# A change to a kernel

A Trainium2 kernel in Tile. Each change is traced through the code before it is run; then its result is given, and at the end why.

## The inputs

From the reference program:

~~~python
D_MODEL = 1024
BATCH = 1
SEQ = 512
DEPTH = 1
RET_HEADS = 4
RET_HEAD_DIM = 128
ATT_HEADS = 4
ATT_HEAD_DIM = 128
IDX_HEADS = 8
IDX_DIM = 64
RET_WIDTH = RET_HEADS * RET_HEAD_DIM
ATT_WIDTH = ATT_HEADS * ATT_HEAD_DIM
MIX_WIDTH = RET_WIDTH + ATT_WIDTH
FFN_HIDDEN = -(-(8 * D_MODEL) // (3 * 256)) * 256
TOPK_MAX = 256
ROPE_THETA = 10000.0
RET_CHUNK = 128
IDX_BLOCK = 128
ATT_BLOCK = 32
LN_EPS = 1e-5
DEEPNORM_ALPHA = (2.0 * DEPTH) ** 0.25
DEEPNORM_BETA = (8.0 * DEPTH) ** -0.25
IN_SIZES = (RET_WIDTH, RET_WIDTH, RET_WIDTH, RET_WIDTH,
            ATT_WIDTH, ATT_WIDTH, ATT_WIDTH,
            IDX_HEADS * IDX_DIM, IDX_DIM, IDX_HEADS)
IN_COLS = sum(IN_SIZES)
IN_SPLITS = tuple(int(s) for s in np.cumsum(IN_SIZES)[:-1])
kernel_name = "hybrid_retention_dsa_deepnorm"
_drawn_inputs = setup_inputs
def setup_inputs(seed: int = 0) -> dict:
    key = jax.random.key(seed)
    ks = jax.random.split(key, 12)
    f32 = jnp.float32
    x = jax.random.normal(ks[0], (BATCH, SEQ, D_MODEL), f32)
    start = jax.random.randint(ks[1], (BATCH, 1), 0, 4096, dtype=jnp.int32)
    positions = (start + jnp.arange(SEQ, dtype=jnp.int32)[None, :]).astype(jnp.int32)
    w_in = jax.random.normal(ks[2], (DEPTH, D_MODEL, IN_COLS), f32) * D_MODEL ** -0.5
    ret_gn_gain = 1.0 + 0.02 * jax.random.normal(ks[3], (DEPTH, RET_WIDTH), f32)
    w_out = jax.random.normal(ks[4], (DEPTH, MIX_WIDTH, D_MODEL), f32) * (MIX_WIDTH ** -0.5 * DEEPNORM_BETA)
    ln_mix_gain = 1.0 + 0.02 * jax.random.normal(ks[5], (DEPTH, D_MODEL), f32)
    ln_mix_bias = 0.02 * jax.random.normal(ks[6], (DEPTH, D_MODEL), f32)
    w_gate_up = jax.random.normal(ks[7], (DEPTH, D_MODEL, 2 * FFN_HIDDEN), f32) * D_MODEL ** -0.5
    w_down = jax.random.normal(ks[8], (DEPTH, FFN_HIDDEN, D_MODEL), f32) * (FFN_HIDDEN ** -0.5 * DEEPNORM_BETA)
    ln_ffn_gain = 1.0 + 0.02 * jax.random.normal(ks[9], (DEPTH, D_MODEL), f32)
    ln_ffn_bias = 0.02 * jax.random.normal(ks[10], (DEPTH, D_MODEL), f32)
    return {"x": x, "positions": positions, "w_in": w_in, "ret_gn_gain": ret_gn_gain,
            "w_out": w_out, "ln_mix_gain": ln_mix_gain, "ln_mix_bias": ln_mix_bias,
            "w_gate_up": w_gate_up, "w_down": w_down,
            "ln_ffn_gain": ln_ffn_gain, "ln_ffn_bias": ln_ffn_bias}
def setup_inputs(seed=0):
    import zlib
    import numpy as np
    out = dict(_drawn_inputs(seed))
    spreads = {}
    factors = {}
    for name, (base, spread) in spreads.items():
        noise = np.random.default_rng([zlib.crc32(name.encode()), seed]).standard_normal(out[name].shape)
        drawn = base * np.exp(spread * noise) if base else spread * noise
        out[name] = __import__('jax').numpy.asarray(drawn.astype(out[name].dtype))
    for name, factor in factors.items():
        out[name] = (out[name] * factor).astype(out[name].dtype)
    return out
~~~

## The kernel

This version passes the check below.

~~~python
import math
from contextlib import ExitStack
import numpy as np
import concourse.bass as bass
import concourse.tile as tile
from concourse import mybir
from concourse._compat import with_exitstack
F32 = mybir.dt.float32
F32R = mybir.dt.float32r
I32 = mybir.dt.int32
AF = mybir.ActivationFunctionType
ALU = mybir.AluOpType
P = 128
S = 512
D = 1024
KT = D // P
NB = S // P
FH = 2816
NF = FH // P
HEADS = 4
IH = 8
TOPK = 128
EPS = 1e-5
ALPHA = 2.0 ** 0.25
ATT_SCALE = 128.0 ** -0.5
IDX_SCALE = (64.0 ** -0.5) * float(np.float32(8.0 ** -0.5))
MASKED = -3.0e38
TAKEN = -3.4e38
TAKEN_EDGE = -3.35e38
NEG = -1.0e30
MAGIC = 12582912.0
TWO_PI = 2.0 * math.pi
MANUAL = False
BIG = TWO_PI * 4096.0
def _parts(value, cuts):
    out, rest = [], value
    for c in cuts:
        q = math.floor(rest / 2.0 ** c) * 2.0 ** c
        out.append(q)
        rest -= q
    return out, rest
BIG_PARTS, BIG_REST = _parts(BIG, (8, 1, -6, -13, -20))
PI_PARTS, PI_REST = _parts(TWO_PI, (-9, -21))
BIG_TAIL = BIG - BIG_PARTS[0] - BIG_PARTS[1] - BIG_PARTS[2]
@with_exitstack
def hybrid_layer_kernel(ctx: ExitStack, tc: tile.TileContext, xT, x, pos, w0, wf, wt, wo,
                        wgu, wd, gng, lmg, lmb, lfg, lfb, ident_d, cols_d, masks_d, decay_d, out):
    nc = tc.nc
    V, A, G, T = nc.vector, nc.scalar, nc.gpsimd, nc.tensor
    const = ctx.enter_context(tc.tile_pool(name="const", bufs=1))
    big = ctx.enter_context(tc.tile_pool(name="big", bufs=1))
    wp = ctx.enter_context(tc.tile_pool(name="wp", bufs=3))
    tp = ctx.enter_context(tc.tile_pool(name="tp", bufs=14))
    sp = ctx.enter_context(tc.tile_pool(name="sp", bufs=6))
    if MANUAL:
        ctx.enter_context(tc.manual_schedule())
    psp = ctx.enter_context(tc.tile_pool(name="psp", bufs=4, space=bass.MemoryType.PSUM))
    def psd(name):
        return psp.tile([P, 512], F32, tag="d", name=name)
    def psu(name):
        return psp.tile([P, 512], F32, tag="u", name=name)
    def tmp(name, dt=F32):
        return tp.tile([P, 512], dt, tag="t", name=name)
    def unit(tag, name, dt=F32):
        return big.tile([P, 4, S], dt, tag=tag, name=name)
    def dma(dst, src):
        nc.sync.dma_start(dst, src)
    def row(v, n):
        return bass.AP(tensor=v.tensor, offset=v.offset, ap=[[0, P], [1, n]])
    def split(eng_lo, hi, lo, src):
        A.copy(hi, src)
        eng_lo.tensor_tensor(lo, src, hi.bitcast(F32), op=ALU.subtract)
    def mm3(acc, lh, ll, rh, rl, first, last):
        T.matmul(acc, lhsT=lh, rhs=rh, start=first, stop=False)
        T.matmul(acc, lhsT=lh, rhs=rl, start=False, stop=False)
        T.matmul(acc, lhsT=ll, rhs=rh, start=False, stop=last)
    xh2 = [unit(f"X{i}", f"xh{i}", F32R) for i in range(2)]
    xl2 = [unit(f"X{2 + i}", f"xl{i}", F32R) for i in range(2)]
    xh = [xh2[kt // 4][:, kt % 4] for kt in range(KT)]
    xl = [xl2[kt // 4][:, kt % 4] for kt in range(KT)]
    cols = const.tile([P, 4], F32, name="cols")
    pos_i = tp.tile([P, S], I32, tag="t", name="pos_i")
    w0r, xr = [], []
    for kt in range(KT):
        r = wp.tile([P, 640], F32, tag="raw", name=f"w0r{kt}")
        q = tmp(f"xr{kt}")
        nc.scalar.dma_start(q, xT[kt]) if kt == 0 else dma(q, xT[kt])
        dma(r, w0[kt])
        w0r.append(r)
        xr.append(q)
        if kt == 1:
            dma(cols, cols_d)
            dma(pos_i, row(pos, S))
    ident = const.tile([P, P], F32, name="ident")
    masks = const.tile([P, 2, P], F32, name="masks")
    dma(ident, ident_d)
    dma(masks, masks_d)
    tables = unit("s7", "tables")
    CT, ST, CI, SI = (tables[:, i] for i in range(4))
    def rotary_tables():
        ang = tmp("ang")
        rr = tmp("rr")
        hh = tmp("hh")
        kk = tmp("kk")
        V.tensor_copy(rr, pos_i)
        V.tensor_scalar(ang, rr, cols[:, 0:1], None, op0=ALU.mult)
        V.tensor_scalar(hh, ang, 1.0 / BIG, MAGIC, op0=ALU.mult, op1=ALU.add)
        V.tensor_scalar(hh, hh, MAGIC, None, op0=ALU.subtract)
        def sub_mul(dst, mult, const_, src):
            V.scalar_tensor_tensor(dst, in0=mult, scalar=-const_, in1=src, op0=ALU.mult, op1=ALU.add)
        for c in BIG_PARTS[:3]:
            sub_mul(ang, hh, c, ang)
        sub_mul(rr, hh, BIG_TAIL, ang)
        V.tensor_scalar(kk, rr, 1.0 / TWO_PI, MAGIC, op0=ALU.mult, op1=ALU.add)
        V.tensor_scalar(kk, kk, MAGIC, None, op0=ALU.subtract)
        sub_mul(ang, kk, PI_PARTS[0], ang)
        sub_mul(ang, hh, BIG_PARTS[3], ang)
        sub_mul(ang, hh, BIG_PARTS[4], ang)
        sub_mul(ang, kk, PI_PARTS[1], ang)
        sub_mul(ang, hh, BIG_REST, ang)
        sub_mul(ang, kk, PI_REST, ang)
        V.tensor_scalar(kk, ang, 1.0 / TWO_PI, MAGIC, op0=ALU.mult, op1=ALU.add)
        V.tensor_scalar(kk, kk, MAGIC, None, op0=ALU.subtract)
        sub_mul(ang, kk, TWO_PI, ang)
        A.activation(ST, ang, AF.Sin, scale=cols[:, 1:2])
        A.activation(rr, ang, AF.Abs)
        A.activation(CT, rr, AF.Sin, scale=-1.0, bias=cols[:, 2:3])
        for q in range(4):
            nc.scalar.dma_start(CI[32 * q:32 * q + 32], CT[0:64:2])
            nc.scalar.dma_start(SI[32 * q:32 * q + 32], ST[64 * (q // 2):64 * (q // 2) + 64:2])
    acc0 = [psd(f"acc0_{i}") for i in range(4)] + [psu("acc0_4")]
    for kt in range(KT):
        wh = wp.tile([P, 640], F32R, tag="wh", name=f"w0h{kt}")
        wl = wp.tile([P, 640], F32R, tag="wl", name=f"w0l{kt}")
        if kt == 0:
            V.tensor_copy(wh, w0r[kt])
            A.copy(xh[kt], xr[kt])
            V.tensor_tensor(wl, w0r[kt], wh.bitcast(F32), op=ALU.subtract)
            G.tensor_tensor(xl[kt], xr[kt], xh[kt].bitcast(F32), op=ALU.subtract)
        else:
            split(V if kt % 2 else G, xh[kt], xl[kt], xr[kt])
            split(V, wh, wl, w0r[kt])
        if kt == 1:
            rotary_tables()
        for p, (a, b) in enumerate(((wh, xh), (wl, xh), (wh, xl))):
            for i in range(5):
                o = 0 if i == 0 else P
                T.matmul(acc0[i][:, o:], lhsT=a[:, i * P:i * P + P], rhs=b[kt][:, o:],
                         start=(kt == 0 and p == 0), stop=(kt == KT - 1 and p == 2))
    def rope(dst, src, ct, st, lo=0):
        t1 = tmp("rt1")
        t2 = tmp("rt2")
        n = slice(lo, S)
        V.tensor_tensor(t1[:, n], src[:, n], ct[:, n], op=ALU.mult)
        V.tensor_tensor(t2[0:64, n], src[64:128, n], st[64:128, n], op=ALU.mult)
        V.tensor_tensor(t2[64:128, n], src[0:64, n], st[0:64, n], op=ALU.mult)
        if dst is not None:
            G.tensor_tensor(dst, t1[:, n], t2[:, n], op=ALU.add)
        return t1, t2
    M = S - P
    qa = big.tile([P, 4, M], F32R, tag="s4", name="qa")
    qb = big.tile([P, 4, M], F32R, tag="s5", name="qb")
    ql = big.tile([P, 4, M], F32R, tag="s6", name="ql")
    kk3 = big.tile([P, 3, S], F32R, tag="s8", name="kk3")
    kh, kl = kk3[:, 0], (kk3[:, 1], kk3[:, 2])
    iwr = tmp("iwr")
    iw = const.tile([P, NB, IH], F32, name="iw")
    def index_rope():
        G.memset(kk3[:, 1:].bitcast(F32), 0.0)
        A.activation(iwr, acc0[0], AF.Copy, scale=IDX_SCALE)
        t1, t2 = rope(None, acc0[0], CI, SI)
        ks = tmp("ks")
        G.tensor_tensor(ks, t1, t2, op=ALU.add)
        for b in (0, 64):
            for i in range(2):
                d = slice(b + 32 * i, b + 32 * i + 32)
                s = slice(b, b + 32)
                A.copy(kh[d], ks[s])
            V.tensor_tensor(kl[0][s], ks[s], kh[s].bitcast(F32), op=ALU.subtract)
            V.tensor_tensor(kl[1][d], ks[s], kh[s].bitcast(F32), op=ALU.subtract)
        yield
        for i in range(4):
            qs = tmp("qs")
            rope(qs[:, P:], acc0[1 + i], CI, SI, P)
            A.copy(qa[:, i], qs[:, P:])
            A.copy(qb[:, i], qs[:, P:])
            G.tensor_tensor(ql[:, i], qs[:, P:], qa[:, i].bitcast(F32), op=ALU.subtract)
            yield
        nc.gpsimd.dma_start(qa[32:64].bitcast(F32), ql[0:32].bitcast(F32))
        nc.gpsimd.dma_start(qa[96:128].bitcast(F32), ql[64:96].bitcast(F32))
        nc.gpsimd.dma_start(qb[0:32].bitcast(F32), ql[32:64].bitcast(F32))
        nc.gpsimd.dma_start(qb[64:96].bitcast(F32), ql[96:128].bitcast(F32))
        iwp = psu("iwp")
        for j in range(1, NB):
            T.transpose(iwp[:, j * P:(j + 1) * P], iwr[:, j * P:(j + 1) * P], ident)
        A.copy(iw[:, 1:], iwp.rearrange("p (j c) -> p j c", c=P)[:, 1:, 32:32 + IH])
        yield
    stream = []
    for c in range(8):
        stream.append((wf[c], "GG"))
        if c == 7:
            stream += [(wt[1, i], "GG") for i in range(2)]
    stream += [(wt[g, i], "GG") for g in (2, 0) for i in range(2)]
    for pair in range(2):
        stream += [(wo[c], "VG") for c in range(4)]
    stream += [(wgu[f], "VV") for f in range(NF)]
    stream += [(wd[c], "VV") for c in range(NF // 2)]
    ready, taken, raws = [], [0], {}
    def prepare():
        k = len(ready)
        if k >= 2 * len(stream):
            return
        src, engs = stream[k // 2]
        if k % 2 == 0:
            raws[0] = wp.tile([P, 2, 1024], F32, tag="raw", name=f"raw{k // 2}")
            dma(raws[0], src)
        h = wp.tile([P, 1024], F32R, tag="wh", name=f"wh{k}")
        l = wp.tile([P, 1024], F32R, tag="wl", name=f"wl{k}")
        split(V if engs[k % 2] == "V" else G, h, l, raws[0][:, k % 2])
        ready.append((h, l))
    def weight(ahead=2):
        k = taken[0]
        taken[0] += 1
        while len(ready) < min(k + 1 + ahead, 2 * len(stream)):
            prepare()
        return ready[k]
    akT = unit("s0", "akT")
    aqT = unit("s1", "aqT")
    rkT = unit("s2", "rkT")
    rqT = unit("s3", "rqT")
    feats = [akT, aqT, rkT, rqT]
    gnb = const.tile([P, S], F32, name="gnb")
    dma(gnb, row(gng, S))
    def proj_feature(c):
        for i in range(2):
            h, l = weight()
            acc = psd(f"pf{c}_{i}")
            for kt in range(KT):
                cs = slice(kt * P, kt * P + P)
                mm3(acc, h[:, cs], l[:, cs], xh[kt], xl[kt], kt == 0, kt == KT - 1)
            rope(feats[c // 2][:, 2 * (c % 2) + i], acc, CT, ST)
            yield
    tok = {}
    def proj_token(g):
        tok[g] = unit(("s4", "s5", "s6")[g], ("av", "rv", "grg")[g])
        accs = [psd(f"pt{g}_{b}") for b in range(NB)]
        for c in range(4):
            h, l = weight()
            for b in range(NB):
                bs = slice(b * P, b * P + P)
                for k in range(2):
                    kt = 2 * c + k
                    ks = slice(k * S, k * S + S)
                    mm3(accs[b], xh[kt][:, bs], xl[kt][:, bs], h[:, ks], l[:, ks], kt == 0, kt == KT - 1)
                if c == 3:
                    if g == 2:
                        sg = tmp("sg")
                        A.activation(sg, accs[b], AF.Silu)
                        G.tensor_tensor(tok[g][:, b], sg, gnb, op=ALU.mult)
                    else:
                        A.copy(tok[g][:, b], accs[b])
            yield
    score = unit("s9", "score")
    def logits(j):
        n = (j + 1) * P
        acc = score[:, j]
        qs = slice((j - 1) * P, j * P)
        for h in range(IH):
            lp = psu(f"lg{j}_{h}")
            q = (qa, qb)[h % 2][:, h // 2, qs]
            T.matmul(lp[:, :n], lhsT=q, rhs=kh[:, :n], start=True, stop=False)
            T.matmul(lp[:, :n], lhsT=q, rhs=kl[h % 2][:, :n], start=False, stop=True)
            rl = tmp("rl")
            A.activation(rl[:, :n], lp[:, :n], AF.Relu)
            wcol = iw[:, j, h:h + 1]
            if h == 0:
                V.tensor_scalar(acc[:, :n], rl[:, :n], wcol, 0.0, op0=ALU.mult, op1=ALU.add)
            else:
                V.scalar_tensor_tensor(acc[:, :n], in0=rl[:, :n], scalar=wcol, in1=acc[:, :n], op0=ALU.mult, op1=ALU.add)
        d = slice(j * P, n)
        V.tensor_tensor(acc[:, d], acc[:, d], masks[:, 0], op=ALU.add)
    def topk(j):
        n = (j + 1) * P
        a = score[:, j, :n]
        for it in range(TOPK // 8):
            m8 = sp.tile([P, 8], F32, tag="m8", name="m8")
            V.max(m8, a)
            V.match_replace(out=a, in_to_replace=m8, in_values=a, imm_value=TAKEN)
            yield
        V.tensor_scalar(a, a, TAKEN_EDGE, NEG, op0=ALU.is_gt, op1=ALU.mult)
        yield
    def chain(*its):
        for it in its:
            yield from it
    def interleave(main, *sides):
        credit = [0.0] * len(sides)
        for _ in main:
            for i, (it, ratio) in enumerate(sides):
                credit[i] += ratio
                while credit[i] >= 1.0 and next(it, "end") != "end":
                    credit[i] -= 1.0
    def drain(it):
        for _ in it:
            pass
    half = const.tile([P, 4], F32, name="half")
    G.memset(half, -0.5)
    def rstd_of(var, n):
        e = sp.tile([P, 4], F32, tag="ve", name="ve")
        r = sp.tile([P, 4], F32, tag="rs", name="rs")
        V.tensor_scalar(e[:, :n], var, EPS, None, op0=ALU.add)
        G.tensor_tensor(r[:, :n], e[:, :n], half[:, :n], op=ALU.pow)
        return r
    mixt = {}
    def put_mix(g, b, src):
        bs = slice(b * P, b * P + P)
        s3 = src.rearrange("p (k c) -> p k c", c=P)
        mh, ml = mixt[g]
        A.copy(mh[:, :, bs], s3)
        V.tensor_tensor(ml[:, :, bs], s3, mh[:, :, bs].bitcast(F32), op=ALU.subtract)
    rt = {}
    def ret_score(b, h):
        sc = psu(f"rs{b}_{h}")
        n = (b + 1) * P
        for d in range(b + 1):
            j = b - d
            T.matmul(sc[:, d * P:(d + 1) * P], lhsT=rkT[:, h, j * P:(j + 1) * P],
                     rhs=rqT[:, h, b * P:(b + 1) * P], start=True, stop=True)
        st = tmp("rst")
        V.tensor_tensor(st[:, :n], sc[:, :n], rt["decay"][:, h, :n], op=ALU.mult)
        rt[b, h] = st
    def ret_inner(b, h):
        if h == 0:
            rt[b] = psu(f"ri{b}")
        hs = slice(h * P, h * P + P)
        for d in range(b + 1):
            T.matmul(rt[b][:, hs], lhsT=rt[b, h][:, d * P:(d + 1) * P], rhs=tok[1][:, b - d, hs],
                     start=(d == 0), stop=(d == b))
    def ret_norm(b):
        st = sp.tile([P, 4, 6], F32, tag="st", name="st")
        mv = sp.tile([P, 4, 2], F32, tag="mv", name="mv")
        for h in range(HEADS):
            V.bn_stats(st[:, h], rt[b][:, h * P:(h + 1) * P])
        for h in range(HEADS):
            V.bn_aggr(mv[:, h], st[:, h])
        r = rstd_of(mv[:, :, 1], 4)
        z = tmp("rz")
        for h in range(HEADS):
            hs = slice(h * P, h * P + P)
            V.tensor_scalar(z[:, hs], rt[b][:, hs], mv[:, h, 0:1], r[:, h:h + 1], op0=ALU.subtract, op1=ALU.mult)
        rt[b] = z
    def ret_gate(b):
        zz = tmp("rzz")
        V.tensor_tensor(zz, rt[b], tok[2][:, b], op=ALU.mult)
        zp = psu(f"rz{b}")
        for h in range(HEADS):
            hs = slice(h * P, h * P + P)
            T.transpose(zp[:, hs], zz[:, hs], ident)
        put_mix(0, b, zp)
    def retention():
        units = [(b, h) for b in range(NB) for h in range(HEADS)]
        for i in range(len(units) + 1):
            if i < len(units):
                ret_score(*units[i])
            if i >= 1:
                ret_inner(*units[i - 1])
                if units[i - 1][1] == HEADS - 1:
                    ret_norm(units[i - 1][0])
            yield
    at = {}
    def att_score(b, h):
        n = (b + 1) * P
        sc = psu(f"as{b}_{h}")
        T.matmul(sc[:, :n], lhsT=aqT[:, h, b * P:n], rhs=akT[:, h, :n], start=True, stop=True)
        bias = masks[:, 1] if b == 0 else score[:, b, :n]
        st = tmp("ast")
        mx = sp.tile([P, 4], F32, tag="mx", name="mx")
        V.tensor_tensor_reduce(out=st[:, :n], in0=sc[:, :n], in1=bias, scale=1.0, scalar=-3.0e38,
                               op0=ALU.add, op1=ALU.max, accum_out=mx[:, 0:1])
        V.tensor_scalar(mx[:, 1:2], mx[:, 0:1], -ATT_SCALE, None, op0=ALU.mult)
        e = tmp("ae")
        A.activation(e[:, :n], st[:, :n], AF.Exp, scale=ATT_SCALE, bias=mx[:, 1:2], accum_out=mx[:, 2:3])
        V.reciprocal(mx[:, 3:4], mx[:, 2:3])
        p = tmp("ap")
        V.tensor_scalar(p[:, :n], e[:, :n], mx[:, 3:4], None, op0=ALU.mult)
        at[b, h] = p
    def att_tr(b, h):
        n = (b + 1) * P
        pt = psu(f"apt{b}_{h}")
        for j in range(b + 1):
            js = slice(j * P, j * P + P)
            T.transpose(pt[:, js], at[b, h][:, js], ident)
        pts = tmp("apts")
        A.copy(pts[:, :n], pt[:, :n])
        at[b, h] = pts
    def att_pv(b, h):
        if h == 0:
            at[b] = psu(f"ao{b}")
        hs = slice(h * P, h * P + P)
        for j in range(b + 1):
            T.matmul(at[b][:, hs], lhsT=tok[0][:, j, hs], rhs=at[b, h][:, j * P:(j + 1) * P],
                     start=(j == 0), stop=(j == b))
        if h == HEADS - 1:
            put_mix(1, b, at[b])
    def scores(b):
        for h in range(HEADS):
            att_score(b, h)
    def values(b):
        for i in range(HEADS + 1):
            if i < HEADS:
                att_tr(b, i)
            if i >= 1:
                att_pv(b, i - 1)
    ir = index_rope()
    next(ir)
    interleave(chain(*[proj_feature(c) for c in range(4)]), (ir, 1.0))
    drain(ir)
    for j in range(1, NB):
        logits(j)
    tk = chain(topk(1), topk(2), topk(3))
    interleave(chain(*[proj_feature(c) for c in range(4, 8)], proj_token(1)), (tk, 3.0))
    rt["decay"] = unit("s7", "decay")
    dma(rt["decay"], decay_d)
    mixt[0] = unit("s8", "mrh", F32R), unit("s10", "mrl", F32R)
    rets = retention()
    interleave(proj_token(2), (tk, 3.0), (rets, 2.0))
    interleave(proj_token(0), (tk, 3.0), (rets, 2.3))
    drain(tk)
    drain(rets)
    mixt[1] = unit("X0", "mah", F32R), unit("X1", "mal", F32R)
    x1p = [big.tile([P, 2, D], F32, tag=f"X{2 + i}", name=f"x1_{i}") for i in range(2)]
    x1 = [x1p[b // 2][:, b % 2] for b in range(NB)]
    gb = big.tile([P, 2, D], F32, tag="s2", name="gbm")
    for b in range(NB):
        dma(x1[b], x[b * P:(b + 1) * P])
    for i, v in enumerate((lmg, lmb)):
        dma(gb[:, i], row(v, D))
    def norm(y, halves, g, store=None):
        st = sp.tile([P, 2, 6], F32, tag="lst", name="lst")
        mv = sp.tile([P, 2], F32, tag="lmv", name="lmv")
        for i in range(2):
            cs = slice(i * S, i * S + S)
            V.scalar_tensor_tensor(y[:, cs], in0=y[:, cs], scalar=ALPHA, in1=halves[i], op0=ALU.mult, op1=ALU.add)
            V.bn_stats(st[:, i], y[:, cs])
        V.bn_aggr(mv, st)
        r = rstd_of(mv[:, 1:2], 1)
        for i in range(2):
            cs = slice(i * S, i * S + S)
            V.scalar_tensor_tensor(y[:, cs], in0=y[:, cs], scalar=mv[:, 0:1], in1=g[:, 0, cs], op0=ALU.subtract, op1=ALU.mult)
        for i in range(2):
            cs = slice(i * S, i * S + S)
            V.scalar_tensor_tensor(y[:, cs], in0=y[:, cs], scalar=r[:, 0:1], in1=g[:, 1, cs], op0=ALU.mult, op1=ALU.add)
            if store is not None:
                dma(store[:, cs], y[:, cs])
    yh = [unit(t, f"yh{i}", F32R) for i, t in enumerate(("s3", "s5"))]
    yl = [unit(t, f"yl{i}", F32R) for i, t in enumerate(("s6", "s7"))]
    def turn(b):
        bs = slice(b * P, b * P + P)
        for i in range(2):
            tr = psu(f"tr{b}_{i}")
            for k in range(4):
                T.transpose(tr[:, k * P:(k + 1) * P], x1[b][:, (4 * i + k) * P:(4 * i + k + 1) * P], ident)
            s3 = tr.rearrange("p (k c) -> p k c", c=P)
            A.copy(yh[i][:, :, bs], s3)
            V.tensor_tensor(yl[i][:, :, bs], s3, yh[i][:, :, bs].bitcast(F32), op=ALU.subtract)
    accm = {}
    def mix_part(pair, g):
        bl = (2 * pair, 2 * pair + 1)
        if g == 0:
            for b in bl:
                accm[b] = [psd(f"mx{b}_{i}") for i in range(2)]
        mh, ml = mixt[g]
        ws = []
        def go(k, b):
            bs = slice(b * P, b * P + P)
            while len(ws) <= k:
                ws.append(weight(0 if len(ws) == 3 else 1 if len(ws) == 2 else 2))
            h, l = ws[k]
            for i in range(2):
                cs = slice(i * S, i * S + S)
                mm3(accm[b][i], mh[:, k, bs], ml[:, k, bs], h[:, cs], l[:, cs], g == 0 and k == 0, g == 1 and k == 3)
        if g == 0:
            for k in range(4):
                for b in bl:
                    go(k, b)
                yield
        else:
            for k in range(2):
                for b in bl:
                    go(k, b)
            yield
            for b in bl:
                for k in range(2, 4):
                    go(k, b)
                norm(x1[b], accm[b], gb)
                yield
    scores(0)
    ret_gate(0)
    ret_gate(1)
    m = mix_part(0, 0)
    next(m)
    scores(1)
    next(m)
    values(0)
    ret_gate(2)
    next(m)
    scores(2)
    next(m)
    values(1)
    ret_gate(3)
    drain(m)
    m = mix_part(0, 1)
    next(m)
    values(2)
    next(m)
    scores(3)
    drain(m)
    m = mix_part(1, 0)
    next(m)
    turn(0)
    next(m)
    values(3)
    next(m)
    turn(1)
    drain(m)
    drain(mix_part(1, 1))
    gf = big.tile([P, 2, D], F32, tag="s9", name="gbf")
    for i, v in enumerate((lfg, lfb)):
        dma(gf[:, i], row(v, D))
    hu = [unit(t, f"hu{i}") for i, t in enumerate(("s0", "s1", "s4", "s8", "s10", "X0"))]
    def hT(f):
        return hu[f // 4][:, f % 4]
    def gate_up(f, parts):
        ws, accs = [], []
        for i in range(2):
            ws.append(weight(1))
            accs.append((psd if f % 2 else psu)(f"gu{f}_{i}"))
        for lo, hi in parts:
            ts = slice(lo, hi)
            for i in range(2):
                h, l = ws[i]
                for kt in range(KT):
                    cs = slice(kt * P, kt * P + P)
                    mm3(accs[i][:, ts], h[:, cs], l[:, cs], yh[kt // 4][:, kt % 4, ts], yl[kt // 4][:, kt % 4, ts],
                        kt == 0, kt == KT - 1)
            yield
        sg = tmp("fg")
        A.activation(sg, accs[0], AF.Silu)
        V.tensor_tensor(hT(f), sg, accs[1], op=ALU.mult)
    first = [gate_up(f, ((0, 256), (256, 512))) for f in range(1)]
    for g in first:
        next(g)
    turn(2)
    turn(3)
    for g in first:
        drain(g)
    for f in range(1, NF):
        drain(gate_up(f, ((0, S),)))
    accd = [[(psu, psd)[b % 2](f"dn{b}_{i}") for i in range(2)] for b in range(NB)]
    LATE = 3
    late = []
    for c in range(NF // 2):
        for i in range(2):
            f = 2 * c + i
            h, l = weight(2 if f < NF - LATE else 0)
            th = tmp("th", F32R)
            tl = tmp("tl", F32R)
            split(V, th, tl, hT(f))
            if f >= NF - LATE:
                late.append((f, h, l, th, tl))
                continue
            for b in range(NB):
                bs = slice(b * P, b * P + P)
                for n in range(2):
                    cs = slice(n * S, n * S + S)
                    mm3(accd[b][n], th[:, bs], tl[:, bs], h[:, cs], l[:, cs], f == 0, False)
    for b in range(NB):
        bs = slice(b * P, b * P + P)
        for n in range(2):
            cs = slice(n * S, n * S + S)
            for f, h, l, th, tl in late:
                mm3(accd[b][n], th[:, bs], tl[:, bs], h[:, cs], l[:, cs], False, f == NF - 1)
        norm(x1[b], accd[b], gf, out[b * P:(b + 1) * P])
def _constants():
    inv = (10000.0 ** (-np.arange(0, 128, 2) / 128.0)).astype(np.float32)
    cols = np.zeros((P, 4), np.float32)
    cols[:, 0] = np.concatenate([inv, inv])
    cols[:64, 1] = 1.0
    cols[64:, 1] = -1.0
    cols[:, 2] = np.float32(math.pi / 2)
    q = np.arange(P)[:, None]
    k = np.arange(P)[None, :]
    masks = np.zeros((P, 2, P), np.float32)
    masks[:, 0] = np.where(k <= q, 0.0, MASKED)
    masks[:, 1] = np.where(k <= q, 0.0, NEG)
    i = np.arange(S)[None, :]
    j = np.arange(P)[:, None]
    decay = np.zeros((P, HEADS, S), np.float32)
    for h in range(HEADS):
        g = 1.0 - 2.0 ** (-5.0 - h)
        decay[:, h] = np.where(i >= j, g ** np.maximum(i - j, 0) * 128.0 ** -0.5, 0.0)
    return np.eye(P, dtype=np.float32), cols, masks, decay
def _layout(x, positions, w_in, ret_gn_gain, w_out, ln_mix_gain, ln_mix_bias, w_gate_up, w_down,
            ln_ffn_gain, ln_ffn_bias):
    x2 = x[0]
    w = w_in[0]
    rq, rk, rv, rg, aq, ak, av = (w[:, 512 * i:512 * i + 512] for i in range(7))
    iq, ik, iw = w[:, 3584:4096], w[:, 4096:4160], w[:, 4160:4168]
    w0 = np.zeros((D, 640), w.dtype)
    w0[:, 0:32] = ik[:, :32]
    w0[:, 32:40] = iw
    w0[:, 64:96] = ik[:, 32:]
    w0[:, 128:] = iq.reshape(D, 4, 2, 2, 32).transpose(0, 1, 3, 2, 4).reshape(D, 512)
    wf = np.stack([ak, aq, rk, rq]).reshape(4, KT, P, 2, 2, P).transpose(0, 3, 2, 4, 1, 5).reshape(8, P, 2, KT * P)
    wt = np.stack([av, rv, rg]).reshape(3, 2, 4, P, 512).transpose(0, 1, 3, 2, 4)
    wo = w_out[0].reshape(4, 2, P, D).transpose(0, 2, 1, 3)
    wgu = w_gate_up[0].reshape(KT, P, 2, NF, P).transpose(3, 1, 2, 0, 4).reshape(NF, P, 2, KT * P)
    wd = w_down[0].reshape(NF // 2, 2, P, D).transpose(0, 2, 1, 3)
    return [("xT", x2.T.reshape(KT, P, S)), ("x", x2), ("pos", positions[0]), ("w0", w0.reshape(KT, P, 640)),
            ("wf", wf), ("wt", wt), ("wo", wo), ("wgu", wgu), ("wd", wd), ("gng", ret_gn_gain[0]),
            ("lmg", ln_mix_gain[0]), ("lmb", ln_mix_bias[0]), ("lfg", ln_ffn_gain[0]), ("lfb", ln_ffn_bias[0])]
def kernel(**inputs):
    import concourse.bacc as _bacc
    from concourse.bass_utils import run_bass_kernel_spmd as _run
    named = _layout(**{k: np.asarray(v) for k, v in inputs.items()})
    named += list(zip(("ident", "cols", "masks", "decay"), _constants()))
    nc = _bacc.Bacc("TRN2", target_bir_lowering=False, num_devices=1)
    arrays, args = {}, []
    for name, a in named:
        a = np.ascontiguousarray(a)
        arrays[f"in_{name}_dram"] = a
        args.append(nc.dram_tensor(f"in_{name}_dram", a.shape, mybir.dt.from_np(a.dtype), kind="ExternalInput").ap())
    args.append(nc.dram_tensor("out_0_dram", (S, D), F32, kind="ExternalOutput").ap())
    with tile.TileContext(nc) as tc:
        hybrid_layer_kernel(tc, *args)
    r = _run(nc, [arrays], core_ids=[0])
    return r.results[0]["out_0_dram"].reshape(1, S, D)
~~~

## The check

Each version is built for the chip and then run in the instruction-level simulator with its race detector on. The run must end, and the outputs must be finite and agree with the reference within bounds. A version can fail by a data race, a semaphore race, a deadlock, NaN or inf, wrong values, a read of memory that it has not written, or a refusal by the build. The simulator fills memory that was never written with NaN and refuses most reads of bytes that still belong to an earlier tile. Tile gives a tile its slot at its first write; tiles of one tag take their slots in the order in which the code first writes them, while other ready work may be reordered; a deadlock over slots is found when the kernel is built. The race detector takes semaphore waits and drains, with what follows from them, as order. Queue order serves between TensorE's matmuls and transposes, except in the row-tile case below; on another engine it does not order a compute instruction's write after an earlier compute instruction's read, whatever the distance. It also counts as data races, when nothing orders them, two engines on one PSUM bank and 32-partition quadrant, reads included; two matmuls from different row tiles of one tiling mode into one bank and quadrant; and two Pool instructions in which different Q7 cores both read or both write the same 16 partitions, the cores being counted from each operand's start partition. A wait on an engine's compute instruction covers its earlier compute instructions. Most reads of SBUF or PSUM bytes last written under another tensor's name are refused, padding included.

## Change 1, to the kernel above

~~~diff
--- before.py
+++ after.py
@@ -30,7 +30,7 @@
 NEG = -1.0e30
 MAGIC = 12582912.0
 TWO_PI = 2.0 * math.pi
-MANUAL = False
+MANUAL = True
 BIG = TWO_PI * 4096.0
 def _parts(value, cuts):
     out, rest = [], value
@@ -52,8 +52,7 @@
     wp = ctx.enter_context(tc.tile_pool(name="wp", bufs=3))
     tp = ctx.enter_context(tc.tile_pool(name="tp", bufs=14))
     sp = ctx.enter_context(tc.tile_pool(name="sp", bufs=6))
-    if MANUAL:
-        ctx.enter_context(tc.manual_schedule())
+    ctx.enter_context(tc.manual_schedule())
     psp = ctx.enter_context(tc.tile_pool(name="psp", bufs=4, space=bass.MemoryType.PSUM))
     def psd(name):
         return psp.tile([P, 512], F32, tag="d", name=name)
@@ -81,20 +80,22 @@
     cols = const.tile([P, 4], F32, name="cols")
     pos_i = tp.tile([P, S], I32, tag="t", name="pos_i")
     w0r, xr = [], []
-    for kt in range(KT):
+    def load_start(kt):
+        if kt >= KT:
+            return
         r = wp.tile([P, 640], F32, tag="raw", name=f"w0r{kt}")
         q = tmp(f"xr{kt}")
-        nc.scalar.dma_start(q, xT[kt]) if kt == 0 else dma(q, xT[kt])
+        (nc.scalar.dma_start if kt == 0 else dma)(q, xT[kt])
         dma(r, w0[kt])
         w0r.append(r)
         xr.append(q)
-        if kt == 1:
-            dma(cols, cols_d)
-            dma(pos_i, row(pos, S))
+    load_start(0)
+    load_start(1)
+    dma(cols, cols_d)
+    dma(pos_i, row(pos, S))
+    load_start(2)
     ident = const.tile([P, P], F32, name="ident")
     masks = const.tile([P, 2, P], F32, name="masks")
-    dma(ident, ident_d)
-    dma(masks, masks_d)
     tables = unit("s7", "tables")
     CT, ST, CI, SI = (tables[:, i] for i in range(4))
     def rotary_tables():
@@ -102,33 +103,39 @@
         rr = tmp("rr")
         hh = tmp("hh")
         kk = tmp("kk")
+        def sub_mul(dst, mult, const_, src):
+            V.scalar_tensor_tensor(dst, in0=mult, scalar=-const_, in1=src, op0=ALU.mult, op1=ALU.add)
+        def nearest(dst, src, inv):
+            V.tensor_scalar(dst, src, inv, MAGIC, op0=ALU.mult, op1=ALU.add)
+            V.tensor_scalar(dst, dst, MAGIC, None, op0=ALU.subtract)
         V.tensor_copy(rr, pos_i)
         V.tensor_scalar(ang, rr, cols[:, 0:1], None, op0=ALU.mult)
-        V.tensor_scalar(hh, ang, 1.0 / BIG, MAGIC, op0=ALU.mult, op1=ALU.add)
-        V.tensor_scalar(hh, hh, MAGIC, None, op0=ALU.subtract)
-        def sub_mul(dst, mult, const_, src):
-            V.scalar_tensor_tensor(dst, in0=mult, scalar=-const_, in1=src, op0=ALU.mult, op1=ALU.add)
+        nearest(hh, ang, 1.0 / BIG)
+        yield
         for c in BIG_PARTS[:3]:
             sub_mul(ang, hh, c, ang)
+        yield
         sub_mul(rr, hh, BIG_TAIL, ang)
-        V.tensor_scalar(kk, rr, 1.0 / TWO_PI, MAGIC, op0=ALU.mult, op1=ALU.add)
-        V.tensor_scalar(kk, kk, MAGIC, None, op0=ALU.subtract)
+        nearest(kk, rr, 1.0 / TWO_PI)
         sub_mul(ang, kk, PI_PARTS[0], ang)
+        yield
         sub_mul(ang, hh, BIG_PARTS[3], ang)
         sub_mul(ang, hh, BIG_PARTS[4], ang)
         sub_mul(ang, kk, PI_PARTS[1], ang)
+        yield
         sub_mul(ang, hh, BIG_REST, ang)
         sub_mul(ang, kk, PI_REST, ang)
-        V.tensor_scalar(kk, ang, 1.0 / TWO_PI, MAGIC, op0=ALU.mult, op1=ALU.add)
-        V.tensor_scalar(kk, kk, MAGIC, None, op0=ALU.subtract)
+        nearest(kk, ang, 1.0 / TWO_PI)
         sub_mul(ang, kk, TWO_PI, ang)
         A.activation(ST, ang, AF.Sin, scale=cols[:, 1:2])
         A.activation(rr, ang, AF.Abs)
         A.activation(CT, rr, AF.Sin, scale=-1.0, bias=cols[:, 2:3])
         for q in range(4):
-            nc.scalar.dma_start(CI[32 * q:32 * q + 32], CT[0:64:2])
-            nc.scalar.dma_start(SI[32 * q:32 * q + 32], ST[64 * (q // 2):64 * (q // 2) + 64:2])
-    acc0 = [psd(f"acc0_{i}") for i in range(4)] + [psu("acc0_4")]
+            dma(CI[32 * q:32 * q + 32], CT[0:64:2])
+            dma(SI[32 * q:32 * q + 32], ST[64 * (q // 2):64 * (q // 2) + 64:2])
+        yield
+    acc0 = [psd("acc0_0")] + [psu(f"acc0_{i}") for i in range(1, 5)]
+    tables_it = rotary_tables()
     for kt in range(KT):
         wh = wp.tile([P, 640], F32R, tag="wh", name=f"w0h{kt}")
         wl = wp.tile([P, 640], F32R, tag="wl", name=f"w0l{kt}")
@@ -140,13 +147,14 @@
         else:
             split(V if kt % 2 else G, xh[kt], xl[kt], xr[kt])
             split(V, wh, wl, w0r[kt])
-        if kt == 1:
-            rotary_tables()
         for p, (a, b) in enumerate(((wh, xh), (wl, xh), (wh, xl))):
-            for i in range(5):
+            for i in (1, 2, 3, 4, 0):
                 o = 0 if i == 0 else P
                 T.matmul(acc0[i][:, o:], lhsT=a[:, i * P:i * P + P], rhs=b[kt][:, o:],
                          start=(kt == 0 and p == 0), stop=(kt == KT - 1 and p == 2))
+        load_start(kt + 3)
+        if kt >= 1:
+            next(tables_it, None)
     def rope(dst, src, ct, st, lo=0):
         t1 = tmp("rt1")
         t2 = tmp("rt2")
@@ -167,32 +175,34 @@
     iw = const.tile([P, NB, IH], F32, name="iw")
     def index_rope():
         G.memset(kk3[:, 1:].bitcast(F32), 0.0)
+        for i in range(4):
+            qs = tmp("qs")
+            rope(qs[:, P:], acc0[1 + i], CI, SI, P)
+            yield
+            A.copy(qa[:, i], qs[:, P:])
+            A.copy(qb[:, i], qs[:, P:])
+            G.tensor_tensor(ql[:, i], qs[:, P:], qa[:, i].bitcast(F32), op=ALU.subtract)
+            yield
+        for d, s in ((qa[32:64], ql[0:32]), (qa[96:128], ql[64:96]), (qb[0:32], ql[32:64]), (qb[64:96], ql[96:128])):
+            nc.gpsimd.dma_start(d.bitcast(F32), s.bitcast(F32))
         A.activation(iwr, acc0[0], AF.Copy, scale=IDX_SCALE)
         t1, t2 = rope(None, acc0[0], CI, SI)
         ks = tmp("ks")
         G.tensor_tensor(ks, t1, t2, op=ALU.add)
+        yield
         for b in (0, 64):
+            s = slice(b, b + 32)
             for i in range(2):
                 d = slice(b + 32 * i, b + 32 * i + 32)
-                s = slice(b, b + 32)
                 A.copy(kh[d], ks[s])
+            yield
             V.tensor_tensor(kl[0][s], ks[s], kh[s].bitcast(F32), op=ALU.subtract)
             V.tensor_tensor(kl[1][d], ks[s], kh[s].bitcast(F32), op=ALU.subtract)
-        yield
-        for i in range(4):
-            qs = tmp("qs")
-            rope(qs[:, P:], acc0[1 + i], CI, SI, P)
-            A.copy(qa[:, i], qs[:, P:])
-            A.copy(qb[:, i], qs[:, P:])
-            G.tensor_tensor(ql[:, i], qs[:, P:], qa[:, i].bitcast(F32), op=ALU.subtract)
-            yield
-        nc.gpsimd.dma_start(qa[32:64].bitcast(F32), ql[0:32].bitcast(F32))
-        nc.gpsimd.dma_start(qa[96:128].bitcast(F32), ql[64:96].bitcast(F32))
-        nc.gpsimd.dma_start(qb[0:32].bitcast(F32), ql[32:64].bitcast(F32))
-        nc.gpsimd.dma_start(qb[64:96].bitcast(F32), ql[96:128].bitcast(F32))
+            yield
         iwp = psu("iwp")
         for j in range(1, NB):
             T.transpose(iwp[:, j * P:(j + 1) * P], iwr[:, j * P:(j + 1) * P], ident)
+        yield
         A.copy(iw[:, 1:], iwp.rearrange("p (j c) -> p j c", c=P)[:, 1:, 32:32 + IH])
         yield
     stream = []
@@ -230,20 +240,43 @@
     rqT = unit("s3", "rqT")
     feats = [akT, aqT, rkT, rqT]
     gnb = const.tile([P, S], F32, name="gnb")
-    dma(gnb, row(gng, S))
+    def const_loads():
+        dma(ident, ident_d)
+        dma(masks, masks_d)
+        dma(gnb, row(gng, S))
+    pending = []
+    def settle():
+        while pending:
+            pending.pop(0)()
+    def dense(items, evac, group=8):
+        for n, item in enumerate(items):
+            item()
+            if n == 0:
+                settle()
+            if n % group == group - 1:
+                yield
+        pending.append(evac)
     def proj_feature(c):
         for i in range(2):
             h, l = weight()
             acc = psd(f"pf{c}_{i}")
-            for kt in range(KT):
-                cs = slice(kt * P, kt * P + P)
-                mm3(acc, h[:, cs], l[:, cs], xh[kt], xl[kt], kt == 0, kt == KT - 1)
-            rope(feats[c // 2][:, 2 * (c % 2) + i], acc, CT, ST)
-            yield
+            def items(acc=acc, h=h, l=l):
+                for kt in range(KT):
+                    cs = slice(kt * P, kt * P + P)
+                    yield lambda: mm3(acc, h[:, cs], l[:, cs], xh[kt], xl[kt], kt == 0, kt == KT - 1)
+            yield from dense(items(), lambda i=i, acc=acc: rope(feats[c // 2][:, 2 * (c % 2) + i], acc, CT, ST), 3)
     tok = {}
     def proj_token(g):
-        tok[g] = unit(("s4", "s5", "s6")[g], ("av", "rv", "grg")[g])
         accs = [psd(f"pt{g}_{b}") for b in range(NB)]
+        def evac(b):
+            if b == 0:
+                tok[g] = unit(("s4", "s5", "s6")[g], ("av", "rv", "grg")[g])
+            if g == 2:
+                sg = tmp("sg")
+                A.activation(sg, accs[b], AF.Silu)
+                G.tensor_tensor(tok[g][:, b], sg, gnb, op=ALU.mult)
+            else:
+                A.copy(tok[g][:, b], accs[b])
         for c in range(4):
             h, l = weight()
             for b in range(NB):
@@ -252,31 +285,33 @@
                     kt = 2 * c + k
                     ks = slice(k * S, k * S + S)
                     mm3(accs[b], xh[kt][:, bs], xl[kt][:, bs], h[:, ks], l[:, ks], kt == 0, kt == KT - 1)
+                settle()
                 if c == 3:
-                    if g == 2:
-                        sg = tmp("sg")
-                        A.activation(sg, accs[b], AF.Silu)
-                        G.tensor_tensor(tok[g][:, b], sg, gnb, op=ALU.mult)
-                    else:
-                        A.copy(tok[g][:, b], accs[b])
-            yield
+                    pending.append(lambda b=b: evac(b))
+                if b != 1:
+                    yield
     score = unit("s9", "score")
     def logits(j):
         n = (j + 1) * P
         acc = score[:, j]
         qs = slice((j - 1) * P, j * P)
-        for h in range(IH):
-            lp = psu(f"lg{j}_{h}")
-            q = (qa, qb)[h % 2][:, h // 2, qs]
-            T.matmul(lp[:, :n], lhsT=q, rhs=kh[:, :n], start=True, stop=False)
-            T.matmul(lp[:, :n], lhsT=q, rhs=kl[h % 2][:, :n], start=False, stop=True)
-            rl = tmp("rl")
-            A.activation(rl[:, :n], lp[:, :n], AF.Relu)
-            wcol = iw[:, j, h:h + 1]
-            if h == 0:
-                V.tensor_scalar(acc[:, :n], rl[:, :n], wcol, 0.0, op0=ALU.mult, op1=ALU.add)
-            else:
-                V.scalar_tensor_tensor(acc[:, :n], in0=rl[:, :n], scalar=wcol, in1=acc[:, :n], op0=ALU.mult, op1=ALU.add)
+        prev = None
+        for h in range(IH + 1):
+            if h < IH:
+                lp = psu(f"lg{j}_{h}")
+                q = (qa, qb)[h % 2][:, h // 2, qs]
+                T.matmul(lp[:, :n], lhsT=q, rhs=kh[:, :n], start=True, stop=False)
+                T.matmul(lp[:, :n], lhsT=q, rhs=kl[h % 2][:, :n], start=False, stop=True)
+                rl = tmp("rl")
+                A.activation(rl[:, :n], lp[:, :n], AF.Relu)
+            if h >= 1:
+                wcol = iw[:, j, h - 1:h]
+                if h == 1:
+                    V.tensor_scalar(acc[:, :n], prev[:, :n], wcol, 0.0, op0=ALU.mult, op1=ALU.add)
+                else:
+                    V.scalar_tensor_tensor(acc[:, :n], in0=prev[:, :n], scalar=wcol, in1=acc[:, :n], op0=ALU.mult, op1=ALU.add)
+            prev = rl
+            yield
         d = slice(j * P, n)
         V.tensor_tensor(acc[:, d], acc[:, d], masks[:, 0], op=ALU.add)
     def topk(j):
@@ -292,13 +327,18 @@
     def chain(*its):
         for it in its:
             yield from it
-    def interleave(main, *sides):
-        credit = [0.0] * len(sides)
+    def pace(it, r):
+        credit = 0.0
+        while True:
+            credit += r
+            while credit >= 1.0:
+                credit -= 1.0
+                next(it, None)
+            yield
+    def run(main, *sides):
         for _ in main:
-            for i, (it, ratio) in enumerate(sides):
-                credit[i] += ratio
-                while credit[i] >= 1.0 and next(it, "end") != "end":
-                    credit[i] -= 1.0
+            for s in sides:
+                next(s, None)
     def drain(it):
         for _ in it:
             pass
@@ -351,10 +391,12 @@
     def ret_gate(b):
         zz = tmp("rzz")
         V.tensor_tensor(zz, rt[b], tok[2][:, b], op=ALU.mult)
+        rt[b] = zz
+    def ret_turn(b):
         zp = psu(f"rz{b}")
         for h in range(HEADS):
             hs = slice(h * P, h * P + P)
-            T.transpose(zp[:, hs], zz[:, hs], ident)
+            T.transpose(zp[:, hs], rt[b][:, hs], ident)
         put_mix(0, b, zp)
     def retention():
         units = [(b, h) for b in range(NB) for h in range(HEADS)]
@@ -362,9 +404,16 @@
             if i < len(units):
                 ret_score(*units[i])
             if i >= 1:
-                ret_inner(*units[i - 1])
-                if units[i - 1][1] == HEADS - 1:
-                    ret_norm(units[i - 1][0])
+                b, h = units[i - 1]
+                ret_inner(b, h)
+                if h == HEADS - 1:
+                    ret_norm(b)
+            yield
+    def gating():
+        for b in range(NB):
+            ret_gate(b)
+            yield
+            ret_turn(b)
             yield
     at = {}
     def att_score(b, h):
@@ -404,26 +453,28 @@
     def scores(b):
         for h in range(HEADS):
             att_score(b, h)
+            if h % 2:
+                yield
     def values(b):
         for i in range(HEADS + 1):
             if i < HEADS:
                 att_tr(b, i)
             if i >= 1:
                 att_pv(b, i - 1)
-    ir = index_rope()
-    next(ir)
-    interleave(chain(*[proj_feature(c) for c in range(4)]), (ir, 1.0))
-    drain(ir)
-    for j in range(1, NB):
-        logits(j)
+            yield
+    const_loads()
+    lg = chain(*[logits(j) for j in range(1, NB)])
     tk = chain(topk(1), topk(2), topk(3))
-    interleave(chain(*[proj_feature(c) for c in range(4, 8)], proj_token(1)), (tk, 3.0))
+    run(chain(*[proj_feature(c) for c in range(4)]), index_rope())
+    run(chain(proj_feature(4), proj_feature(5)), pace(lg, 2.25))
+    run(chain(proj_feature(6), proj_feature(7)), pace(tk, 1.5))
+    run(proj_token(1), pace(tk, 1.5))
     rt["decay"] = unit("s7", "decay")
     dma(rt["decay"], decay_d)
     mixt[0] = unit("s8", "mrh", F32R), unit("s10", "mrl", F32R)
     rets = retention()
-    interleave(proj_token(2), (tk, 3.0), (rets, 2.0))
-    interleave(proj_token(0), (tk, 3.0), (rets, 2.3))
+    run(proj_token(2), pace(tk, 1.0), pace(rets, 0.8))
+    run(proj_token(0), pace(tk, 1.0), pace(rets, 0.8))
     drain(tk)
     drain(rets)
     mixt[1] = unit("X0", "mah", F32R), unit("X1", "mal", F32R)
@@ -482,47 +533,31 @@
             for k in range(4):
                 for b in bl:
                     go(k, b)
+                settle()
                 yield
         else:
             for k in range(2):
                 for b in bl:
                     go(k, b)
-            yield
+                settle()
+                yield
             for b in bl:
                 for k in range(2, 4):
                     go(k, b)
-                norm(x1[b], accm[b], gb)
+                settle()
+                pending.append(lambda b=b: norm(x1[b], accm[b], gb))
                 yield
-    scores(0)
-    ret_gate(0)
-    ret_gate(1)
-    m = mix_part(0, 0)
-    next(m)
-    scores(1)
-    next(m)
-    values(0)
-    ret_gate(2)
-    next(m)
-    scores(2)
-    next(m)
-    values(1)
-    ret_gate(3)
-    drain(m)
-    m = mix_part(0, 1)
-    next(m)
-    values(2)
-    next(m)
-    scores(3)
-    drain(m)
-    m = mix_part(1, 0)
-    next(m)
+    settle()
+    gat = gating()
+    for b in range(NB):
+        next(gat), next(gat)
+    drain(scores(0))
+    run(mix_part(0, 0), pace(chain(values(0), scores(1), values(1)), 3.0))
+    run(mix_part(0, 1), pace(chain(scores(2), values(2)), 2.0))
+    run(mix_part(1, 0), pace(chain(scores(3), values(3)), 2.0))
     turn(0)
-    next(m)
-    values(3)
-    next(m)
     turn(1)
-    drain(m)
-    drain(mix_part(1, 1))
+    run(mix_part(1, 1))
     gf = big.tile([P, 2, D], F32, tag="s9", name="gbf")
     for i, v in enumerate((lfg, lfb)):
         dma(gf[:, i], row(v, D))
@@ -542,19 +577,22 @@
                     cs = slice(kt * P, kt * P + P)
                     mm3(accs[i][:, ts], h[:, cs], l[:, cs], yh[kt // 4][:, kt % 4, ts], yl[kt // 4][:, kt % 4, ts],
                         kt == 0, kt == KT - 1)
-            yield
-        sg = tmp("fg")
-        A.activation(sg, accs[0], AF.Silu)
-        V.tensor_tensor(hT(f), sg, accs[1], op=ALU.mult)
-    first = [gate_up(f, ((0, 256), (256, 512))) for f in range(1)]
-    for g in first:
-        next(g)
+                if i == 0:
+                    settle()
+            yield
+        def act():
+            sg = tmp("fg")
+            A.activation(sg, accs[0], AF.Silu)
+            V.tensor_tensor(hT(f), sg, accs[1], op=ALU.mult)
+        pending.append(act)
+    g = gate_up(0, ((0, 256), (256, 512)))
+    next(g)
     turn(2)
     turn(3)
-    for g in first:
-        drain(g)
+    drain(g)
     for f in range(1, NF):
         drain(gate_up(f, ((0, S),)))
+    settle()
     accd = [[(psu, psd)[b % 2](f"dn{b}_{i}") for i in range(2)] for b in range(NB)]
     LATE = 3
     late = []
~~~

### Trace

1. Hunks in order.
 - `MANUAL` becomes True, and `tc.manual_schedule()` is entered always.
 - Loads move into `load_start(kt)`, three deep, on tags raw and t. The ident, masks and gnb loads move to `const_loads()`.
 - `rotary_tables` becomes a generator with five yields, and its CI/SI copies go to the sync queue.
 - acc0: one tile of tag d and four of tag u, with matmul order 1,2,3,4,0.
 - `index_rope` is reordered, with query blocks first and key blocks after.
 - `pending`, `settle` and `dense` defer evacuations. `proj_feature` uses group 3, and `proj_token` defers its evacuations.
 - `logits` becomes a generator with a one-head lag. `interleave` gives way to `pace` and `run`.
 - `ret_gate` is split into gate and turn. `scores` and `values` become generators.
 - The driver has new ratios. `mix_part` and `gate_up` defer `norm` and `act`.

2. Start loads. `load_start(0..2)` fills three raw slots, and the body of kt issues `load_start(kt + 3)` after the matmuls of kt. Trip 0 loads 3, trip 4 loads 7, and trip 5 asks for 8 and returns. All of `w0r[0..7]` exist before use. This closes.

3. Tables. `next(tables_it, None)` runs at kt=1..7, seven times against five yields. The fifth call (kt=5) runs the Sin lines and the CI/SI copies. `rope` comes later, so CT, ST, CI and SI have writers first. The destinations of the copies are slices of 32 partitions, with dim 0 carrying the partitions. This closes.

4. Does `index_rope` finish in its one `run`? It yields 4*2=8 times, then once after `ks`, 2*2=4 times in the b loop, once after the transposes and once at the end: 15. In `dense`, `n % group == group - 1` with group 3 and eight items holds at n=2 and n=5 only, so each `proj_feature(c)` yields 4 times and four of them 16. Fifteen calls reach the iw copy. `s` and `d` in the b loop are set before use, and d keeps its i=1 value for `kl[1][d]`. qa, qb, kh, kl and iw are complete, and ident is loaded by `const_loads()` first.

5. Closures. In `items()` the lambda reads kt and cs late, but `item()` is called before the generator advances. The evacuation lambda binds i and acc, and c is a parameter. `evac(b)` in `proj_token` has b bound, and `tok[g]` is made at b==0. These close.

6. PSUM tag d while acc0_0 is still held: its reads come on the 9th side call, while pf1_1 is first written before the 7th main yield. pf0_0 has been read by its rope at the first item of pf0_1, so a released slot stands free, given allocation from a free pool. No cycle follows.

7. Do the logits finish? The driver line is `run(chain(proj_feature(4), proj_feature(5)), pace(lg, 2.25))`. The main side yields 2 features * 2 columns * 2 = 8 times.
 - `pace` adds 2.25 on each call: call 1 makes 2 nexts (credit 0.25), call 4 brings the total to 9, and call 8 to 18.
 - `logits(j)` yields for h=0..8, nine times, and its mask add stands after the last yield.
 - Nexts 1..9 are the nine yields of `logits(1)`. Next 10 does its mask add and starts `logits(2)`.
 - Next 18 is the ninth yield of `logits(2)`, so the mask add for j=2 has not run.
 - `logits(3)` needs nexts 19..27, and 28 for its mask add. None of them is made.

8. Is `lg` advanced anywhere else? After that line the driver does not name `lg` again; up to `drain(rets)` its side generators are `tk` and `rets`: `pace(tk, 1.5)` twice, `pace(tk, 1.0)` twice, `pace(rets, 0.8)` twice, and `drain(tk)`, `drain(rets)`. There is no `drain(lg)` and no second pace over it. The old code ran `for j in range(1, NB): logits(j)` in full. So nothing writes `score[:, 3]`, and `score[:, 2, 256:384]` lacks its causal mask.

9. Who reads block 3? `topk(j)` yields 17 times, 51 in all. The tk budget is 12 over `proj_feature(6)` and `(7)`, 18 over `proj_token(1)` (3 yields for each of 4 c, times 1.5), then 12 and 12, and `drain(tk)` ends it. `topk(3)` therefore starts, at next 35, during `proj_token(2)`. Its first instruction is `V.max(m8, a)` with a = `score[:, 3, :512]`. Tag s9 has held no tile before `score` (gf comes much later), and `score` is a real tile because j=1 and j=2 wrote to it, so the read meets bytes never written. Every schedule reaches it.

10. What would follow if the read went on? The bytes are NaN in the simulator, so m8 gets NaN. Later a comparison against `TAKEN_EDGE` could turn block 3 into finite biases that select nothing properly. The read itself comes first.

11. Remaining places. Gating runs eight nexts, gate and turn for each b. Attention: `mix_part(0, 0)` gives 4*3=12 nexts for 5+2+5=12 yields, and `mix_part(0, 1)` and `(1, 0)` give 8 for 7 each, so `values(3)` completes before `mix_part(1, 1)`.

12. Tag d in `mix_part(1, 0)`: at k=0, mx3_0 is first written before `settle()` issues norm(1), which reads mx1_0 and mx1_1. Does this close a cycle? PE waits for norm(1) on Vector, whose own inputs are earlier matmuls, and nothing before it on Vector needs mx3. By engine order it proceeds. Whether the manual mode demands release in whole-program order is not printed. norm(3) is settled in the first half of `gate_up(0)`, before `turn(3)`. x1, yh and hu take tags whose last readers are already issued.

13. Forecast: the certain fault is the logits generator, advanced 18 times where 28 are needed. It leaves score block 3 unwritten and block 2 unmasked. It should be met as a read of never-written memory in `topk(3)`. NaN is the nearest other name for the same event, and a slot deadlock at mx3 is only possible.

Verdict before the run: it reads memory that it has not written, or goes out of bounds (chance of passing: 3 in 100).

### Result

The version read memory that it had not written, or went out of bounds.

~~~text
RuntimeError: Attempt to read data for sbuf tensor score_336 (id: 62) accessed memory that's uninitialized
~~~

## Trying a fix

Steps 7 to 9 found this fault. The message's `score_336` is the tile `score`, and the refused bytes are likely block 3, read by `V.max` in `topk(3)`. Eight calls must supply 28 advances, so the pace becomes 3.5; the other generators get enough.

~~~diff
--- before.py
+++ after.py
@@ -467,5 +467,5 @@
     tk = chain(topk(1), topk(2), topk(3))
     run(chain(*[proj_feature(c) for c in range(4)]), index_rope())
-    run(chain(proj_feature(4), proj_feature(5)), pace(lg, 2.25))
+    run(chain(proj_feature(4), proj_feature(5)), pace(lg, 3.5))
     run(chain(proj_feature(6), proj_feature(7)), pace(tk, 1.5))
     run(proj_token(1), pace(tk, 1.5))
~~~

Eight calls at 3.5 make exactly 28 advances, and the last runs the mask add of `logits(3)` before `topk(1)` starts and before `rv` takes tag s5. Each `rl` and `lp` is released within a head or two, so the tags t and u should hold. The build already accepted the rest, but code after `topk(3)` may never have been simulated, so a fault in the deferred `norm` or attention remains possible. Chance of passing: 85 in 100.

The patched version passed the check.

The pass confirms that the longer pacing closes the read and that nothing later failed in the simulator; the patched version was not run on a chip. The patch cures the fault and gives up no part of the change: the logits still run between the projection groups. The count fits exactly, with no spare advance, so a `group` that gives fewer yields, or a larger number of heads, would reopen the gap, and a `drain(lg)` after that line would guard it.

## Why change 1 failed

The check's rule that bytes must be written before they are read decides the case. Before the change, the plain loop over `logits(j)` ran every block to its end, mask add included, before the first `topk` advance; no ratio could cut it short.

A chip would be harmed too (not run): the last 128 queries would select keys from leftover SBUF bytes, and block 2 would lack its causal mask.

The trace in hindsight. The forecast of the trace was right, and steps 7 to 9 decided it.

Step 6 leaned on "given allocation from a free pool", and step 12 left open what the manual mode demands for mx3. A deadlock over slots is found when the kernel is built, and the failing version was built and ran as far as the read in the simulator, so neither order deadlocks the build. The patched version keeps both orders and passes.

The missing mask add for j=2 came from the same shortfall, and the patched version makes it. The NaN route of step 10 was not run, because the simulator stopped at the read.

To carry over. When straight-line code that writes a buffer becomes a generator advanced by a pacing ratio, count the main loop's yields times the ratio against the generator's yields plus one for any code after the last yield. Then look for a drain before the first reader.
